# A change to a kernel

A Trainium2 kernel in raw Bass. Each change is traced through the code before it is run; then its result is given, and at the end why.

## The inputs

From the reference program:

~~~python
D_MODEL = 1024
BATCH = 1
SEQ = 256
DEPTH = 2
CHUNK = 64
Q_BLOCK = 128
NORM_EPS = 1e-6
MAX_STREAM_OFFSET = 4096
GDN_HEADS = 8
GDN_DK = 128
GDN_DV = 128
CONV_WIDTH = 4
GDN_QKV = 2 * GDN_HEADS * GDN_DK + GDN_HEADS * GDN_DV
GDN_Z = GDN_HEADS * GDN_DV
MLA_HEADS = 8
MLA_Q_LORA = 384
MLA_KV_LORA = 256
MLA_NOPE = 128
MLA_ROPE = 64
MLA_V = 128
MLA_QK_DIM = MLA_NOPE + MLA_ROPE
ROPE_BASE = 10000.0
D_FF = 4 * D_MODEL
N_BRANCHES = 2
PROJ_SIZES = (GDN_QKV, GDN_Z, GDN_HEADS, GDN_HEADS, MLA_Q_LORA, MLA_KV_LORA, MLA_ROPE, N_BRANCHES * D_MODEL)
PROJ_WIDTH = GDN_QKV + GDN_Z + 2 * GDN_HEADS + MLA_Q_LORA + MLA_KV_LORA + MLA_ROPE + N_BRANCHES * D_MODEL
kernel_name = "hybrid_gdn_mla_sandwich_trunk"
~~~

The reference program's inputs, by name, type and shape:

~~~text
x: float32 [1, 256, 1024]
positions: int32 [1, 256]
w_in: float32 [2, 1024, 6864]
conv_w: float32 [2, 4, 3072]
A_log: float32 [2, 8]
dt_bias: float32 [2, 8]
gdn_norm_w: float32 [2, 128]
q_a_norm_w: float32 [2, 384]
w_uq: float32 [2, 384, 1536]
kv_a_norm_w: float32 [2, 256]
w_ukv: float32 [2, 256, 2048]
w_branch_a: float32 [2, 1024, 1024]
w_branch_b: float32 [2, 1024, 1024]
w_out: float32 [2, 1024, 1024]
pre_mix_norm_w: float32 [2, 1024]
post_mix_norm_w: float32 [2, 1024]
pre_ffn_norm_w: float32 [2, 1024]
post_ffn_norm_w: float32 [2, 1024]
w_ff1: float32 [2, 1024, 4096]
w_ff2: float32 [2, 4096, 1024]
~~~

## The kernel

This version passes the check below. Parts that the changes do not touch are left out, as marked.

~~~python
from contextlib import ExitStack
import math
import numpy as np
import concourse.bass as bass
from concourse import mybir
F32 = mybir.dt.float32
F32R = mybir.dt.float32r
I32 = mybir.dt.int32
ALU = mybir.AluOpType
ACT = mybir.ActivationFunctionType
AX = mybir.AxisListType.X
P = 128
DEPTH, D, S = 2, 1024, 256
KD = D // P
# ... lines 15 to 20 left out
QKV = 3 * H * DK
FF = 4 * D
KF = FF // P
# ... lines 24 to 30 stand in the diff
GDN = KVA + KKV
# ... lines 32 to 38 stand in the diff
    for kind, count, pieces in (("v", 4, 2), ("q", 4, 2), ("k", 4, 2), ("lat", 3, 2), ("kn", 4, 0.5), ("vt", 4, 0.5),
                                ("uq", 6, 1), ("z", 4, 2), ("gate", 8, 2), ("ya", 4, 2), ("yb", 4, 2),
                                ("out", 4, 2), ("ff1", 16, 2), ("ff2", 4, 8)):
# ... lines 42 to 45 left out
JOBS, NPIECE = jobs_of_a_layer()
FIRST = {}
# ... lines 48 to 53 left out
def steps_through(n, job=False):
    if job:
        return sum(len(p) for _, _, p in JOBS[:n + 1])
# ... lines 57 to 63 left out
def schedule():
    o = [("start", 0), ("sq", 0), ("sq", 1), ("sqsum", 0), ("sq", 2), ("sq", 3), ("sqsum", 1), ("norm", 0)]
    late = []
    def job(kind, i, after=None):
        o.append(("job", FIRST[kind] + i))
        flush()
        if after:
            late.append((after, i))
    def flush():
        o.extend(late)
        late.clear()
# ... lines 75 to 106 left out
    o.append(("ktrans", 0))
    job("kn", 2)
    o += [("ktrans", 1), ("latn", 1)]
    job("kn", 3)
# ... lines 111 to 139 stand in the diff
            o.append(("pv", n - 1))
        o.append(("tr", n))
        if n + 2 < 6:
            o.append(("sc", n + 2))
# ... lines 144 to 173 left out
ORDER = schedule()
def build(nc, x_in, pos_in, w_in, ab_in, prm_in, cst_in, out):
    with ExitStack() as ctx:
# ... lines 177 to 185 left out
        def psum(name):
            return ctx.enter_context(nc.psum_tensor(name, [P, 512], F32))
# ... lines 188 to 191 left out
        cst = keep("cst", [P, NCST])
# ... lines 193 to 209 left out
        def ph(name, shape, kib, dtype=F32):
            assert R0 + kib * KIB + size(shape) <= nc.sbuf_usable_end, name
            return at(name, shape, dtype, R0 + int(kib * KIB))
        uh = ph("uh", [P, KD, S], 0, F32R)
        ul = ph("ul", [P, KD, S], 8, F32R)
# ... lines 215 to 220 left out
        LT = ph("LT", [P, 4, 4, P], 60)
        XT = ph("XT", [P, 4, 4, P], 68)
# ... lines 223 to 235 left out
        kr = ph("kr", [P, S], 119)
        krz = ph("krz", [P, 2, S], 84)
        vt = ph("vt", [P, NT, H, DK], 120)
# ... lines 239 to 246 stand in the diff
        st = ph("st", [P, H, DK], 56)
        vn1 = ph("vn1", [P, H, DK], 60)
        rr = ph("rr", [P, H, DK], 64)
# ... lines 250 to 264 left out
        fusq = ph("fusq", [P, KD, S], 24)
        fh = ph("fh", [P, KF, S], 16, F32R)
        fl = ph("fl", [P, KF, S], 48, F32R)
        fr = [ph(f"fr{i}", [P, 512], 80 + 2 * i) for i in range(4)]
# ... lines 269 to 279 stand in the diff
        def over_heads(ap, n):
            return ap.rearrange("p (a w) -> p a w", a=1).broadcast_to([P, n, ap.shape[1]])
        def along(ap, w):
            return ap.rearrange("p (n a) -> p n a", a=1).broadcast_to([P, ap.shape[1], w])
        def S_(name):
            return ctx.enter_context(nc.semaphore(name))
        loaded = [S_(f"loaded{i}") for i in range(RING)]
        s_tab, s_x, s_in, s_out = S_("s_tab"), S_("s_x"), S_("s_in"), S_("s_out")
        s_trig, s_trig_a = S_("s_trig"), S_("s_trig_a")
        hi_ready, lo_ready, steps_done = S_("hi_ready"), S_("lo_ready"), S_("steps_done")
        act_evac, dve_evac = S_("act_evac"), S_("dve_evac")
        rises_per_layer = {}
        def signal(name, rises):
            s = S_(name)
            rises_per_layer[s.name] = rises
            return s
# ... lines 296 to 305 left out
        tap0, dt_fut, dt_mm, dt_arg = (signal("tap0", 12), signal("dt_fut", 4), signal("dt_mm", 4), signal("dt_arg", 4))
        vtrans_mm, vtrans_out, nrm_sq, nrm_mm = (signal("vtrans_mm", 4), signal("vtrans_out", 4), signal("nrm_sq", 8), signal("nrm_mm", 8))
        nrm_r, nrm_out, lat_sq, lat_mm = (signal("nrm_r", 16), signal("nrm_out", 8), signal("lat_sq", 3), signal("lat_mm", 2))
        lat_r, lat_norm, lat_hi, lat_lo = (signal("lat_r", 4), signal("lat_norm", 2), signal("lat_hi", 2), signal("lat_lo", 2))
# ... lines 310 to 318 stand in the diff
        on_mm, on_r, on_o, on_z = (signal("on_mm", 4), signal("on_r", 8), signal("on_o", 4), signal("on_z", 4))
        on_hi, on_lo, qr_mm, qr_b = (signal("on_hi", 4), signal("on_lo", 4), signal("qr_mm", 2), signal("qr_b", 4))
        qr_out, sc_mm, sm_mask, sm_max = (signal("qr_out", 2), signal("sc_mm", 6), signal("sm_mask", 6), signal("sm_max", 6))
        sm_sub, sm_exp, sm_sum, sm_rec = (signal("sm_sub", 6), signal("sm_exp", 6), signal("sm_sum", 6), signal("sm_rec", 6))
# ... lines 323 to 328 left out
        def due(l, s, n):
            return l * rises_per_layer[s.name] + n
# ... lines 331 to 338 left out
        def piece_width(n):
            kind = next(k for k, _, p in JOBS if n in p)
            return KQ * 256 if kind == "uq" else PIECE
        def splits_wanted(j):
# ... lines 343 to 349 stand in the diff
        @block.sync
        def _(sp):
            sp.dma_start(pos_i[:], pos_in).then_inc(s_tab, 16)
            sp.dma_start(cst[:, C_FREQ:NCST], cst_in[:, C_FREQ:NCST]).then_inc(s_tab, 16)
            sp.dma_start(xT[:], x_in).then_inc(s_x, 16)
            sp.dma_start(prm_all[:], prm_in).then_inc(s_in, 16)
            sp.dma_start(cst[:, 0:C_FREQ], cst_in[:, 0:C_FREQ]).then_inc(s_in, 16)
            sp.dma_start(ab_all[:], ab_in).then_inc(s_in, 16)
            with sp.Fori(0, DEPTH * NPIECE // RING) as i:
                for s in range(RING):
                    sp.wait_ge(lo_ready, i * RING + s + 1)
                    sp.dma_start(raw[s][:], w_in[i * RING + s]).then_inc(loaded[s], 16)
# ... lines 362 to 368 left out
        def _(pe):
            mm = nc.tensor.matmul
            pe.sem_inc(steps_done, RING)
            def banks_free(l, j):
                if j >= 3:
                    by_act, n = evacs_through(j - 3)
                    if by_act:
                        pe.wait_ge(act_evac, l * NACT_EVAC + n)
                    else:
                        pe.wait_ge(dve_evac, l * NDVE_EVAC + n)
            def piece(l, n):
                pe.wait_ge(lo_ready, l * NPIECE + n + 1 + RING)
                return whi[n % RING], wlo[n % RING]
            def chunk_products(bank, n, k0, kcount, cols, ahi, alo, first, last, total_k, need=None):
                h_, l_ = whi[n % RING], wlo[n % RING]
                nch = cols // P
                for k in range(kcount):
                    if need is not None:
                        need(k0 + k)
                    for c in range(nch):
                        ws = slice(k * cols + c * P, k * cols + (c + 1) * P)
                        o_ = bank[:, c * S:(c + 1) * S]
                        is_first = first and k == 0 and c == 0
                        is_last = last and k == kcount - 1 and c == nch - 1
                        mm(o_, h_[:, ws], ahi[:, k0 + k, :], start=is_first, stop=False, skip_group_check=True)
# ... lines 394 to 408 stand in the diff
                elif kind in ("ya", "yb", "out"):
                    a_, b_ = {"ya": (oh, ol), "yb": (ah, al), "out": (hh, hl)}[kind]
                    if kind == "yb" and i == 0:
# ... lines 412 to 417 left out
                    for h_, n in enumerate(pieces):
                        piece(l, n)
                        r = chunk_products(bank, n, 4 * h_, 4, 256, a_, b_, h_ == 0, h_ == 1, KD, need)
                        r.then_inc(steps_done, 1)
                elif kind == "uq":
# ... lines 423 to 427 left out
                    r.then_inc(steps_done, 1)
# ... lines 429 to 509 left out
            def vtrans(l, i):
# ... lines 511 to 519 left out
            def nrm(l, i):
# ... lines 521 to 527 left out
            def latn(l, i):
# ... lines 529 to 542 left out
            def ktrans(l, half):
# ... lines 544 to 549 left out
            def decay(l, g):
# ... lines 551 to 556 left out
                else:
                    pe.wait_ge(dec_out, due(l, dec_out, 2 * (g - 1)))
                for e, h in enumerate(heads_of(g)):
                    cols = slice(e * P, (e + 1) * P)
                    ts_ = slice(g // 2 * P, (g // 2 + 1) * P)
# ... lines 562 to 606 stand in the diff
                r.then_inc(t_stm, 1)
            def t_ks(l, half):
                pe.wait_ge(t_sto, due(l, t_sto, half + 1))
# ... lines 610 to 613 left out
            def t_v1(l, half):
# ... lines 615 to 619 left out
            def t_o(l, half):
                pe.wait_ge(t_v1o, due(l, t_v1o, half + 1))
                pe.wait_ge(qd_out, due(l, qd_out, 2))
# ... lines 623 to 629 left out
            def onrm(l, i):
# ... lines 631 to 636 left out
            def qrope(l, i):
# ... lines 638 to 643 left out
            def sc(l, n):
# ... lines 645 to 659 left out
            def tr(l, n):
# ... lines 661 to 666 left out
            def pv(l, n):
# ... lines 668 to 679 left out
            def ysum(l, w):
                pe.wait_ge(y_add, due(l, y_add, 2 * w + 2))
                for n in range(2):
                    if n:
                        pe.wait_ge(y_sq, due(l, y_sq, 4 * w + 4))
                    for e in range(2):
# ... lines 686 to 693 stand in the diff
                for what, n in ORDER:
                    if what in do:
                        do[what](l, n)
        @block.scalar
        def _(act):
            A = nc.scalar.activation
            def copy(o_, i_):
                return A(o_, i_, ACT.Copy)
            def split_hi(l, n):
                s = n % RING
                w = piece_width(n)
                act.wait_ge(loaded[s], (l * (NPIECE // RING) + n // RING + 1) * 16)
                act.wait_ge(steps_done, l * NSTEP + steps_through(n - RING) + RING)
                copy(whi[s][:, 0:w], raw[s][:, 0:w]).then_inc(hi_ready, 1)
            def rsqrt(l, rises, n, out_, in_, scale, bias_exp):
                A(out_, in_, ACT.Ln, scale=scale, bias=eps_col).then_inc(rises, 1)
                act.wait_ge(rises, due(l, rises, 2 * n + 1))
                A(out_, out_, ACT.Exp, scale=-0.5, bias=bias_exp).then_inc(rises, 1)
# ... lines 712 to 717 left out
            def squares(l, _):
                for n in range(4, 8):
                    sq_(l, n)
            def norm(l, w):
# ... lines 722 to 732 left out
            def fsplit_x(l, _):
                for c in range(KD):
# ... lines 735 to 737 left out
                    A(fuh[:, c, :], xT[:, c, :], ACT.Identity,
                      scale=prm[:, PRE_FFN + c:PRE_FFN + c + 1]).then_inc(fu_hi, 1)
            def logits(l, _):
# ... lines 741 to 749 left out
            def job(l, j):
                kind, i, _ = JOBS[j]
                bank = dense[j % 3]
                if kind not in EVAC_BY_ACT and kind not in ("lat", "out", "ff2"):
                    return
                act.wait_ge(steps_done, products_done(l, j))
                pair = slice(2 * i, 2 * i + 2)
                if kind in ("v", "q", "k"):
                    n = j
                    dst, chunk0 = conv_place(n)
                    for c in range(2):
                        x_ = A(dst[:, 2 * (n % 4) + c, :], bank[:, c * S:(c + 1) * S], ACT.Identity,
                               scale=prm[:, CONV + 3 * (QKV // P) + chunk0 + c:CONV + 3 * (QKV // P) + chunk0 + c + 1])
                    x_.then_inc(tap0, 1)
                    if n >= 2:
                        act.wait_ge(conv_mid, due(l, conv_mid, 6 * (n - 1)))
                    copy(cb[n % 2][:], bank[:]).then_inc(act_evac, 1)
                elif kind == "lat":
                    if i < 2:
                        A(sq_kv[:] if i == 0 else sq_q[:, 0:512], bank[:], ACT.Square).then_inc(lat_sq, 1)
                    else:
                        A(sq_q[:, 512:768], bank[:, 0:S], ACT.Square).then_inc(lat_sq, 1)
                elif kind == "uq":
                    dst = qn[:, pair, :] if i < 4 else qr[:, 2 * (i - 4):2 * (i - 4) + 2, :]
                    copy(dst, bank[:]).then_inc(act_evac, 1)
                elif kind == "kn":
                    copy(kn[:, pair, :], bank[:]).then_inc(act_evac, 1)
                elif kind == "vt":
                    h0 = 4 * (i // 2)
                    copy(vt[:, i % 2, h0:h0 + 4, :], bank[:]).then_inc(act_evac, 1)
                elif kind == "z":
                    if i == 0:
                        act.wait_ge(qd_out, due(l, qd_out, 2))
                    A(zs[:, pair, :], bank[:], ACT.Silu).then_inc(act_evac, 1)
                elif kind in ("out", "ff2"):
                    w = kind == "ff2"
                    if i >= 2:
                        act.wait_ge(y_add, due(l, y_add, 2 * w + i - 1))
                    A(sq[min(i, 1)][:], bank[:], ACT.Square).then_inc(y_sq, 1)
# ... lines 789 to 792 left out
            def vtrans(l, i):
# ... lines 794 to 796 left out
            def lnexp(l, i):
                nc.scalar.preload_act_table_set("natural_log_exp_and_others")
                if i == 0:
                    act.wait_ge(gc_copied, due(l, gc_copied, 3))
                    A(sm[:, 11, :], sm[:, 9, :], ACT.Exp).then_inc(gc_exp, 1)
                    A(sm[:, 13, :], sm[:, 10, :], ACT.Exp).then_inc(gc_exp, 1)
            def nrm(l, i):
# ... lines 804 to 807 left out
                if i in (2, 3):
                    act.wait_ge(vtrans_mm, due(l, vtrans_mm, 4))
                    act.wait_ge(dt_arg, due(l, dt_arg, i + 1))
                    A(qd[:, 4 * (i - 2):4 * (i - 1), :], side[2 if i == 2 else 0][:], ACT.Exp).then_inc(dec_eg, 1)
            def decay(l, g):
                act.wait_ge(dt_arg, due(l, dt_arg, g + 1))
                A(DT[:, g], DT[:, g], ACT.Exp).then_inc(dec_exp, 1)
            def latn(l, n):
                act.wait_ge(lat_mm, due(l, lat_mm, n + 1))
                if n:
                    act.wait_ge(lat_norm, due(l, lat_norm, 1))
                rsqrt(l, lat_r, n, rl[:], side[4][:, 0:S], 1.0 / (QL if n else KVL), 0.0)
# ... lines 820 to 831 stand in the diff
            def t_o(l, half):
                hs = slice(4 * half, 4 * half + 4)
                act.wait_ge(t_om, due(l, t_om, half + 1))
                copy(oT[:, hs, 0:P], side[half][:])
                copy(oT[:, hs, P:2 * P], side[2 + half][:]).then_inc(t_oo, 1)
            def onrm(l, i):
# ... lines 838 to 841 left out
            def osplit(l, i):
                act.wait_ge(on_z, due(l, on_z, i + 1))
                copy(oh[:, 2 * i:2 * i + 2, :], oT[:, 2 * i:2 * i + 2, :]).then_inc(on_hi, 1)
            def sc(l, n):
                act.wait_ge(sm_sub, due(l, sm_sub, n + 1))
                A(E[n % 2][:], E[n % 2][:], ACT.Exp, scale=float((DK + ROPE) ** -0.5)).then_inc(sm_exp, 1)
            def tr(l, n):
# ... lines 849 to 851 left out
                copy(PT[n % 2][:], side[2][:]).then_inc(tr_out, 1)
            def pv(l, n):
# ... lines 854 to 856 left out
                copy(ah[:, hs[0]:hs[0] + nh, qt * P:(qt + 1) * P], side[3 + n % 2][:, 0:nh * P]).then_inc(pv_hi, 1)
            def sig(l, _):
                nc.scalar.preload_act_table(ACT.Sigmoid)
                act.wait_ge(dve_evac, l * NDVE_EVAC + evacs_through(FIRST["gate"] + 7)[1])
                flat = gates[:].rearrange("p b c s -> p (b c s)")
                for i in range(4):
                    part = flat[:, i * 1024:(i + 1) * 1024]
                    A(part, part, ACT.Sigmoid).then_inc(sig_done, 1)
                nc.scalar.preload_act_table_set("natural_log_exp_and_others")
            def hsplit(l, i):
                act.wait_ge(h_sum, due(l, h_sum, i + 1))
                copy(hh[:, 2 * i:2 * i + 2, :], hA[:, 2 * i:2 * i + 2, :]).then_inc(h_hi, 1)
            def post(l, w):
                act.wait_ge(y_mm, due(l, y_mm, w + 1))
                rsqrt(l, y_r, w, rn[0][:, 0:S], side[1][:, 0:S], 1.0 / D, 0.0)
            def fsplit(l, i):
# ... lines 873 to 879 stand in the diff
            act.wait_ge(s_trig, 20)
            A(sinT[:], ang[:, 1, :], ACT.Sin).then_inc(s_trig_a, 1)
            act.wait_ge(s_x, 16)
# ... lines 883 to 890 left out
        def _(dve):
            V = nc.vector
            TT, TS, STT = V.tensor_tensor, V.tensor_scalar, V.scalar_tensor_tensor
            dve.sem_inc(lo_ready, RING)
            dve.sem_inc(x_by_dve, 2)
# ... lines 896 to 910 left out
            def norm(l, w):
# ... lines 912 to 917 left out
                def low(c):
# ... lines 919 to 921 left out
                for c in range(4):
                    for e in (2 * c, 2 * c + 1):
                        x_ = STT(utmp[:, e, :], xT[:, e, :], col(PRE_MIX + e), rn[1][:, 0:S], ALU.mult, ALU.mult)
# ... lines 925 to 930 left out
            def ab(l, _):
                dve.wait_ge(ab_t, due(l, ab_t, 1))
                V.tensor_copy(abT[:], side[1][0:16, 0:S]).then_inc(ab_t_copied, 1)
            def logits(l, _):
# ... lines 935 to 963 left out
            def conv(l, n):
# ... lines 965 to 967 left out
                for back in range(1, 4):
                    for c in range(2):
                        m = 2 * (back - 1) + c
                        y_, x_ = dst[:, 2 * (n % 4) + c, back:], cb[n % 2][:, c, 0:S - back]
# ... lines 972 to 979 left out
            def nrm(l, i):
# ... lines 981 to 983 left out
            def latn(l, n):
# ... lines 985 to 999 left out
            def qrope(l, i):
# ... lines 1001 to 1003 left out
                TT(tmp, side[4][:].rearrange("p (c s) -> p c s", c=2), over_heads(sinT[:], 2), ALU.mult).then_inc(qr_b, 1)
                TT(q_, q_, over_heads(cosT[:], 2), ALU.mult).then_inc(qr_b, 1)
                dve.wait_ge(qr_b, due(l, qr_b, 2 * i + 2))
                TT(q_, q_, tmp, ALU.add).then_inc(qr_out, 1)
# ... lines 1008 to 1012 left out
            def ktrans(l, half):
# ... lines 1014 to 1017 left out
            def decay(l, g):
# ... lines 1019 to 1021 left out
                for e, h in enumerate(heads_of(g)):
                    beta = sm[:, 8, 16 * (g // 2) + 8 + h:16 * (g // 2) + 9 + h]
# ... lines 1024 to 1041 stand in the diff
                   ALU.mult).then_inc(t_v0o, 1)
            def t_v1(l, half):
                dve.wait_ge(t_v1m, due(l, t_v1m, half + 1))
                TT(vn1[:, 4 * half:4 * half + 4, :], heads4(side[2 + half][:]), along(small(8, 1, 4 * half, 8), P),
                   ALU.mult).then_inc(t_v1o, 1)
            def t_ks(l, half):
                hs = slice(4 * half, 4 * half + 4)
                dve.wait_ge(t_ksm, due(l, t_ksm, half + 1))
                TT(rr[:, hs, :], heads4(side[half][:]), along(small(11, 1, 4 * half), P), ALU.mult).then_inc(t_kst, 1)
                dve.wait_ge(t_kst, due(l, t_kst, half + 1))
                TT(rr[:, hs, :], vtok[:, 1, hs, :], rr[:, hs, :], ALU.subtract).then_inc(t_kso, 1)
            def onrm(l, i):
# ... lines 1054 to 1056 left out
            def osplit(l, i):
                p_ = slice(2 * i, 2 * i + 2)
                dve.wait_ge(on_hi, due(l, on_hi, i + 1))
                TT(ol[:, p_, :], oT[:, p_, :], f32(oh[:, p_, :]), ALU.subtract).then_inc(on_lo, 1)
            def sc(l, n):
# ... lines 1062 to 1064 left out
                mask = amask[:, P * (1 - qt):2 * P]
# ... lines 1066 to 1079 left out
            def pv(l, n):
# ... lines 1081 to 1083 left out
                where = (slice(None), slice(hs[0], hs[0] + nh), slice(qt * P, (qt + 1) * P))
                TT(al[where], side[3 + n % 2][:, 0:nh * P].rearrange("p (e c) -> p e c", e=nh), f32(ah[where]),
                   ALU.subtract).then_inc(pv_lo, 1)
            def job(l, j):
                kind, i, _ = JOBS[j]
                bank = dense[j % 3]
                if kind in EVAC_BY_ACT:
                    return
                dve.wait_ge(steps_done, products_done(l, j))
                pair = slice(2 * (i % 4), 2 * (i % 4) + 2)
                b2 = bank[:].rearrange("p (c s) -> p c s", c=2)
                if kind == "gate":
                    V.tensor_copy(gates[:, i // 4, pair, :], b2).then_inc(dve_evac, 1)
                elif kind == "ya":
                    dve.wait_ge(sig_done, due(l, sig_done, 4))
                    TT(hA[:, pair, :], b2, gates[:, 0, pair, :], ALU.mult).then_inc(dve_evac, 1)
                elif kind == "lat":
                    dve.wait_ge(lat_sq, due(l, lat_sq, i + 1))
                    for c in range(2 if i < 2 else 1):
                        x_ = TS(latT[:, 2 * i + c, :], bank[:, c * S:(c + 1) * S], col(KVA + c if i == 0 else QA + 2 * i - 2 + c),
                                None, ALU.mult)
                    if i == 2:
                        x_ = V.tensor_copy(krx[:], bank[:, S:2 * S])
                    x_.then_inc(dve_evac, 1)
                elif kind in ("out", "ff2"):
                    w = kind == "ff2"
                    dve.wait_ge(y_sq, due(l, y_sq, 4 * w + i + 1))
                    for c in range(2):
                        x_ = TS(yT[:, 2 * i + c, :], bank[:, c * S:(c + 1) * S], col((POST_FFN if w else POST_MIX) + 2 * i + c),
                                None, ALU.mult)
                    x_.then_inc(dve_evac, 1)
                elif kind == "yb":
                    TT(hB[i % 2][:].rearrange("p (c s) -> p c s", c=2), b2, gates[:, 1, pair, :],
                       ALU.mult).then_inc(dve_evac, 1)
                    dve.wait_ge(dve_evac, l * NDVE_EVAC + evacs_through(j)[1])
                    TT(hA[:, pair, :], hA[:, pair, :], hB[i % 2][:].rearrange("p (c s) -> p c s", c=2),
                       ALU.add).then_inc(h_sum, 1)
                elif kind == "ff1":
                    if i == 0:
                        dve.wait_ge(rnorm, due(l, rnorm, 4))
                    STT(fr[i % 4][:].rearrange("p (c s) -> p c s", c=2), b2, 0.0, over_heads(rn[1][:, 0:S], 2), ALU.max,
                        ALU.mult).then_inc(dve_evac, 1)
# ... lines 1126 to 1129 left out
            def post(l, w):
# ... lines 1131 to 1135 left out
                def add(c):
                    dve.wait_ge(y_scaled, due(l, y_scaled, 4 * w + c + 1))
                    pair = slice(2 * c, 2 * c + 2)
                    TT(xT[:, pair, :], xT[:, pair, :], yT[:, pair, :], ALU.add).then_inc(x_by_dve, 1)
                def low(c):
                    if w == 0:
                        x_pair = x_by_pool if c % 2 else x_by_dve
                        dve.wait_ge(x_pair, due(l, x_pair, 3 + c // 2))
                        for e in (2 * c, 2 * c + 1):
                            dve.wait_ge(fu_hi, due(l, fu_hi, e + 1))
                            STT(ful[:, e, :], xT[:, e, :], col(PRE_FFN + e), f32(fuh[:, e, :]), ALU.mult,
                                ALU.subtract).then_inc(fu_lo, 1)
# ... lines 1148 to 1155 left out
                low(2)
                low(3)
            def fsplit(l, i):
                dve.wait_ge(f_hi, due(l, f_hi, i + 1))
# ... lines 1160 to 1166 stand in the diff
            dve.wait_ge(s_tab, 2 * 16)
            n_ = [2]
            def step(ins):
# ... lines 1170 to 1200 left out
        def _(pool):
            G = nc.gpsimd.tensor_tensor
            def nrm(l, i):
# ... lines 1204 to 1207 left out
                G(sq[i % 2][:], src, src, ALU.mult).then_inc(nrm_sq, 1)
            def dt(l, g):
                pool.wait_ge(gc_copied, due(l, gc_copied, 1))
                gc_m = sm[:, 9, 16 * (g // 2) + 4 * (g % 2):16 * (g // 2) + 4 * (g % 2) + 4]
                G(DT[:, g], over_heads(future, 4), along(gc_m, P), ALU.subtract).then_inc(dt_fut, 1)
            def latn(l, n):
                if n == 1:
                    for half in range(2):
# ... lines 1216 to 1218 left out
                        G(qd[:, hs, :], qT[:, hs, P:2 * P], qd[:, hs, :], ALU.mult).then_inc(qd_out, 1)
            def squares(l, _):
                for c in (0, 4):
                    pool.wait_ge(squared, due(l, squared, 4 + c // 2 + 2))
                    G(fusq[:, c:c + 2, :], fusq[:, c:c + 2, :], fusq[:, c + 2:c + 4, :], ALU.add).then_inc(sq_sum_pool, 1)
            def yadd(l, n):
                pool.wait_ge(y_sq, due(l, y_sq, 4 * (n // 2) + n % 2 + 2))
# ... lines 1226 to 1236 stand in the diff
                if i >= 2:
                    pool.wait_ge(on_mm, due(l, on_mm, i - 1))
                G(sq[i % 2][:], src, src, ALU.mult).then_inc(on_sq, 1)
            def osplit(l, i):
                o_ = oT[:, 2 * i:2 * i + 2, :].rearrange("p c s -> p (c s)")
                pool.wait_ge(on_o, due(l, on_o, i + 1))
                pool.wait_ge(act_evac, l * NACT_EVAC + evacs_through(FIRST["z"] + 3)[1])
                G(o_, o_, zs[:, 2 * i:2 * i + 2, :].rearrange("p c s -> p (c s)"), ALU.mult).then_inc(on_z, 1)
            def fsplit(l, i):
                pool.wait_ge(dve_evac, l * NDVE_EVAC + evacs_through(FIRST["ff1"] + i)[1])
                G(fr[i % 4][:], fr[i % 4][:], fr[i % 4][:], ALU.mult).then_inc(f_sq, 1)
            def post(l, w):
                for c in (1, 3):
# ... lines 1250 to 1256 stand in the diff
            pool.sem_inc(x_by_pool, 2)
            with pool.Fori(0, DEPTH) as l:
                for what, n in ORDER:
                    if what in do:
                        do[what](l, n)
def constants():
    c = np.zeros((P, NCST), np.float32)
    i = np.arange(P)
# ... lines 1265 to 1274 stand in the diff
    freq = np.float32(10000.0) ** (-np.arange(0, ROPE, 2, dtype=np.float32) / np.float32(ROPE))
    c[:, C_FREQ] = freq[i % (ROPE // 2)]
    c[:, C_FREQ + 2] = i < ROPE
# ... lines 1278 to 1332 left out
        out.append(np.concatenate(cols, axis=1))
    return np.ascontiguousarray(np.stack(out, axis=1))
# ... lines 1335 to 1355 left out
~~~

## The check

Each version is built for the chip and then run in the instruction-level simulator with its race detector on. The run must end, and the outputs must be finite and agree with the reference within bounds. A version can fail by a data race, a semaphore race, a deadlock, NaN or inf, wrong values, a read of memory that it has not written, or a refusal by the build. The simulator fills memory that was never written with NaN and refuses most reads of bytes that still belong to an earlier tile. The race detector takes semaphore waits and drains, with what follows from them, as order. Queue order serves between TensorE's matmuls and transposes, except in the row-tile case below; on another engine it does not order a compute instruction's write after an earlier compute instruction's read, whatever the distance. It also counts as data races, when nothing orders them, two engines on one PSUM bank and 32-partition quadrant, reads included; two matmuls from different row tiles of one tiling mode into one bank and quadrant; and two Pool instructions in which different Q7 cores both read or both write the same 16 partitions, the cores being counted from each operand's start partition. A wait on an engine's compute instruction covers its earlier compute instructions. Most reads of SBUF or PSUM bytes last written under another tensor's name are refused, padding included.

## Change 1, to the kernel above

~~~diff
--- before.py
+++ after.py
@@ -24,7 +24,8 @@
 PIECE = 1024
 PI_BELOW = 3.1415925
 RING = 4
-SIZES = [2 ** i for i in range(1, 7)]
+QUAD = 32
+SIZES = [2, 4, 8, 16]
 PRE_MIX, POST_MIX, PRE_FFN, POST_FFN, CONV = 0, KD, 2 * KD, 3 * KD, 4 * KD
 QA = CONV + 4 * (QKV // P)
 KVA = QA + KQ
@@ -32,7 +33,7 @@
 ALOG = GDN + 1
 DTB = ALOG + H
 NPRM = DTB + H
-C_ID, C_UT, C_NEG, C_M1, C_LV, C_ONE, C_PERM, C_AM, C_FREQ = 0, 128, 256, 384, 512, 896, 1024, 1152, 1408
+C_ID, C_UT, C_NEG, C_M1, C_IQ, C_LV, C_ONE, C_PERM, C_AM, C_FREQ = 0, 128, 256, 384, 416, 448, 512, 640, 768, 1024
 NCST = C_FREQ + 4
 def jobs_of_a_layer():
     jobs, n = [], 0
@@ -111,29 +112,37 @@
     for g in range(4):
         o.append(("decay", g))
         job("vt", g)
-    for g in range(4):
-        o.append(("x1", g))
-        if g == 1:
-            job("uq", 0)
+    o += [("zero", 0), ("x1", 0)]
+    job("uq", 0)
+    def halves(kind, i):
+        o.append(("half", FIRST[kind] + i))
+        yield
+        job(kind, i)
+        yield
+    def fillers():
+        for i in range(1, 6):
+            job("uq", i)
+            if i >= 4:
+                late.append(("qrope", i - 4))
+            yield
+        for i in range(4):
+            yield from halves("z", i)
+        for i in range(2):
+            yield from halves("gate", i)
+    fill = fillers()
     for lv in range(len(SIZES)):
-        for step in ("lvP", "lvV", "lvT"):
-            for g in range(4):
-                o.append((step, lv * 4 + g))
-            if step == "lvP" and lv < 5:
-                job("uq", 1 + lv)
-                if lv >= 3:
-                    late.append(("qrope", lv - 3))
-    flush()
-    steps = ("t_v0", "t_st", "t_ks", "t_v1", "t_o")
-    for n, step in enumerate(steps):
+        for step in ("lvP", "lvV"):
+            o.append((step, lv))
+            next(fill)
+    for step in ("pairP", "pairV", "lastP", "lastV"):
+        o.append((step, 0))
+        next(fill)
+    for step in ("t_v0", "t_st", "t_ks", "t_v1", "t_o"):
         o += [(step, 0), (step, 1)]
-        if n < 4:
-            job("z", n)
-    o.append(("lnexp", 1))
-    job("gate", 0)
-    o += [("sc", 0), ("sc", 1), ("onrm", 0), ("onrm", 1)]
-    job("gate", 1)
-    o += [("onrm", 2), ("onrm", 3)]
+        next(fill)
+    for _ in fill:
+        pass
+    o += [("lnexp", 1), ("sc", 0), ("sc", 1), ("onrm", 0), ("onrm", 1), ("onrm", 2), ("onrm", 3)]
     for n in range(6):
         job("gate", 2 + n)
         if n:
@@ -239,8 +248,10 @@
         utmp = ph("utmp", [P, KD, S], 99)
         usq = ph("usq", [P, KD, S], 107)
         abT = ph("abT", [16, S], 116)
-        X = ph("X", [P, 4, 4, P], 52)
-        PB = ph("PB", [P, 4, 4, 64], 32)
+        Xq = ph("Xq", [P, 4, 4, QUAD], 52)
+        XTq = ph("XTq", [P, 4, 4, QUAD], 54)
+        PBq = ph("PBq", [P, 4, 4, QUAD], 56)
+        W64 = ph("W64", [P, 4, 4, 64], 32)
         qd = ph("qd", [P, H, P], 36)
         zs = ph("zs", [P, H, S], 16)
         vn0 = ph("vn0", [P, H, DK], 52)
@@ -269,11 +280,13 @@
         pos_i = ph("pos_i", [P, S], 0, I32)
         ang = ph("ang", [P, 4, S], 8)
         dense = [psum(f"dense{i}") for i in range(3)]
-        side = [psum(f"side{i}") for i in range(5)]
+        sides = ctx.enter_context(nc.psum_tensor("sides", [P, 5, 512], F32))
+        side = [sides[:, i, :] for i in range(5)]
         ident = cst[:, C_ID:C_ID + P]
         upto = cst[:, C_UT:C_UT + P]
         future = cst[:, C_NEG:C_NEG + P]
-        below1 = cst[:, C_M1:C_M1 + P]
+        minus_below1 = cst[:, C_M1:C_M1 + QUAD]
+        ident_q = cst[:, C_IQ:C_IQ + QUAD]
         ones = cst[:, C_ONE:C_ONE + P]
         perm = cst[:, C_PERM:C_PERM + P]
         amask = cst[:, C_AM:C_AM + S]
@@ -310,9 +323,13 @@
         kr_mm, kr_b, kr_out, ktrans_mm = (signal("kr_mm", 1), signal("kr_b", 3), signal("kr_out", 2), signal("ktrans_mm", 2))
         ktrans_out, dec_mm, dec_exp = (signal("ktrans_out", 2), signal("dec_mm", 4), signal("dec_exp", 4))
         dec_eg, dec_out, qd_out = (signal("dec_eg", 2), signal("dec_out", 8), signal("qd_out", 2))
-        x1_mask, x1_xt, x1_mm, x1_out = (signal("x1_mask", 4), signal("x1_xt", 4), signal("x1_mm", 4), signal("x1_out", 4))
-        lv_p, lv_p_out, lv_v = (signal("lv_p", 24), signal("lv_p_out", 24), signal("lv_v", 24))
-        lv_x, lv_t, lv_t_out = (signal("lv_x", 24), signal("lv_t", 24), signal("lv_t_out", 24))
+        x1_copied, x1_mask, x1_xt, x1_x = (signal("x1_copied", 4), signal("x1_mask", 1), signal("x1_xt", 1), signal("x1_x", 1))
+        lv_p, lv_p_out, lv_v, lv_x, lv_xt = (signal("lv_p", 4), signal("lv_p_out", 4), signal("lv_v", 4), signal("lv_x", 4),
+                                             signal("lv_xt", 4))
+        zero_turn, xt_zeroed, w_zeroed, xt_diag, w_diag = (signal("zero_turn", 4), signal("xt_zeroed", 3), signal("w_zeroed", 1), signal("xt_diag", 4), signal("w_diag", 2))
+        pair_p, pair_p_out, pair_v, pair_xt, pair_x = (signal("pair_p", 1), signal("pair_p_out", 1), signal("pair_v", 1),
+                                                       signal("pair_xt", 2), signal("pair_x", 1))
+        last_p, last_p_out, last_v, last_xt = (signal("last_p", 2), signal("last_p_out", 2), signal("last_v", 2), signal("last_xt", 2))
         t_v0m, t_v0o, t_stm, t_sto = (signal("t_v0m", 2), signal("t_v0o", 2), signal("t_stm", 2), signal("t_sto", 2))
         t_ksm, t_kst, t_kso, t_v1m = (signal("t_ksm", 2), signal("t_kst", 2), signal("t_kso", 2), signal("t_v1m", 2))
         t_v1o, t_om, t_oo, on_sq = (signal("t_v1o", 2), signal("t_om", 2), signal("t_oo", 2), signal("on_sq", 4))
@@ -343,7 +360,7 @@
             return NPIECE if j == NJOB - 1 else min(JOBS[j][2][-1] + RING, NPIECE)
         splits_at, seen = [], 0
         for what, n in ORDER:
-            goal = splits_wanted(n) if what == "job" else 2 if (what, n) == ("norm", 0) else seen
+            goal = splits_wanted(n) if what == "job" else min(JOBS[n][2][0] + RING, NPIECE) if what == "half" else 2 if (what, n) == ("norm", 0) else seen
             splits_at.append(range(seen, max(seen, goal)))
             seen = max(seen, goal)
         assert seen == NPIECE
@@ -394,15 +411,24 @@
                         mm(o_, h_[:, ws], alo[:, k0 + k, :], start=False, stop=False, skip_group_check=True)
                         x_ = mm(o_, l_[:, ws], ahi[:, k0 + k, :], start=False, stop=is_last, skip_group_check=True)
                 return x_
+            def half(l, j):
+                banks_free(l, j)
+                n = JOBS[j][2][0]
+                piece(l, n)
+                chunk_products(dense[j % 3], n, 0, 4, 256, uh, ul, True, False, KD).then_inc(steps_done, 1)
             def job(l, j):
                 kind, i, pieces = JOBS[j]
                 bank = dense[j % 3]
-                banks_free(l, j)
+                begun = ("half", j) in ORDER
+                if not begun:
+                    banks_free(l, j)
                 if kind in ("v", "q", "k", "z", "gate", "lat"):
                     def need(k):
                         if kind == "v" and i == 0:
                             pe.wait_ge(u_lo, due(l, u_lo, k // 2 + 1))
                     for h_, n in enumerate(pieces):
+                        if begun and h_ == 0:
+                            continue
                         piece(l, n)
                         r = chunk_products(bank, n, 4 * h_, 4, 256, uh, ul, h_ == 0, h_ == 1, KD, need)
                         r.then_inc(steps_done, 1)
@@ -562,45 +588,77 @@
                     mm(side[b_][:, cols], kT[:, h, ts_], kT[:, h, ts_], start=True, stop=True)
                     r = mm(side[b_ + 1][:, cols], kT[:, h, ts_], qT[:, h, ts_], start=True, stop=True)
                 r.then_inc(dec_mm, 1)
-            def x1(l, g):
-                pe.wait_ge(x1_xt, due(l, x1_xt, g + 1))
-                pe.wait_ge(dec_out, due(l, dec_out, 8))
-                for e in range(4):
-                    r = nc.tensor.transpose(side[g][:, e * P:(e + 1) * P], XT[:, g, e, :], ident)
-                r.then_inc(x1_mm, 1)
             def evens(ap, s):
                 return ap.rearrange("p (b two s) -> p b two s", two=2, s=s)[:, :, 0, :]
-            def lvP(l, i):
-                lv, g = divmod(i, 4)
-                s = SIZES[lv]
+            def quads():
+                for g in range(4):
+                    for r in range(4):
+                        for b in range(4):
+                            yield b, g, (b + r) % 4, slice(QUAD * b, QUAD * (b + 1))
+            def lvP(l, lv):
+                pe.wait_ge(s_in, 3 * 16)
                 if lv == 0:
-                    pe.wait_ge(x1_out, due(l, x1_out, g + 1))
+                    pe.wait_ge(x1_x, due(l, x1_x, 1))
                 else:
-                    pe.wait_ge(lv_t_out, due(l, lv_t_out, i - 3))
-                for e in range(4):
-                    r = mm(side[g][:, e * 64:(e + 1) * 64], LT[:, g, e, :], evens(X[:, g, e, :], s), start=True, stop=True)
+                    pe.wait_ge(lv_xt, due(l, lv_xt, lv))
+                for b, g, e, rows in quads():
+                    r = mm(side[e][rows, 16 * g:16 * (g + 1)], LT[rows, g, e, rows], evens(Xq[rows, e, g, :], SIZES[lv]),
+                           start=True, stop=True)
                 r.then_inc(lv_p, 1)
-            def lvV(l, i):
-                g = i % 4
-                pe.wait_ge(lv_p_out, due(l, lv_p_out, i + 1))
-                for e in range(4):
-                    r = mm(side[g][:, e * 64:(e + 1) * 64], XT[:, g, e, :], PB[:, g, e, :], start=True, stop=True)
+            def lvV(l, lv):
+                pe.wait_ge(s_in, 3 * 16)
+                pe.wait_ge(lv_p_out, due(l, lv_p_out, lv + 1))
+                for b, g, e, rows in quads():
+                    r = mm(side[e][rows, 16 * g:16 * (g + 1)], XTq[rows, e, g, :], PBq[rows, e, g, 0:16], start=True, stop=True)
                 r.then_inc(lv_v, 1)
-            def lvT(l, i):
-                g = i % 4
-                pe.wait_ge(lv_x, due(l, lv_x, i + 1))
-                for e in range(4):
-                    r = nc.tensor.transpose(side[g][:, e * P:(e + 1) * P], X[:, g, e, :], ident)
-                r.then_inc(lv_t, 1)
+            def pairP(l, _):
+                pe.wait_ge(s_in, 3 * 16)
+                pe.wait_ge(lv_x, due(l, lv_x, 4))
+                for g in range(4):
+                    for k in range(4):
+                        for p in range(2):
+                            e, up, low = (k + 2 * p) % 4, slice(64 * p, 64 * p + QUAD), slice(64 * p + QUAD, 64 * p + 64)
+                            r = mm(side[e][low, QUAD * g:QUAD * (g + 1)], LT[up, g, e, low], Xq[up, e, g, :], start=True, stop=True)
+                r.then_inc(pair_p, 1)
+            def pairV(l, _):
+                pe.wait_ge(s_in, 3 * 16)
+                pe.wait_ge(pair_p_out, due(l, pair_p_out, 1))
+                pe.wait_ge(lv_xt, due(l, lv_xt, 4))
+                for g in range(4):
+                    for k in range(4):
+                        for p in range(2):
+                            e, up, low = (k + 2 * p) % 4, slice(64 * p, 64 * p + QUAD), slice(64 * p + QUAD, 64 * p + 64)
+                            mm(side[e][up, QUAD * g:QUAD * (g + 1)], PBq[low, e, g, :], XTq[low, e, g, :], start=True, stop=True)
+                        e, low = (k + 1) % 4, slice(QUAD, 2 * QUAD)
+                        r = mm(side[e][low, P + QUAD * g:P + QUAD * (g + 1)], XTq[low, e, g, :], PBq[low, e, g, :],
+                               start=True, stop=True)
+                r.then_inc(pair_v, 1)
+            def lastP(l, _):
+                pe.wait_ge(s_in, 3 * 16)
+                pe.wait_ge(pair_xt, due(l, pair_xt, 2))
+                for t in range(2):
+                    for n in range(8):
+                        g, e = 2 * t + n // 4, n % 4
+                        r = mm(side[t][64:128, 64 * n:64 * (n + 1)], LT[0:64, g, e, 64:128], W64[0:64, g, e, :], start=True, stop=True)
+                    r.then_inc(last_p, 1)
+            def lastV(l, _):
+                for t in range(2):
+                    pe.wait_ge(s_in, 3 * 16)
+                    pe.wait_ge(last_p_out, due(l, last_p_out, t + 1))
+                    for n in range(8):
+                        g, e = 2 * t + n // 4, n % 4
+                        r = mm(side[2 + t][0:64, 64 * n:64 * (n + 1)], W64[64:128, g, e, :], XT[64:128, g, e, 64:128],
+                               start=True, stop=True)
+                    r.then_inc(last_v, 1)
             def t_v0(l, half):
-                pe.wait_ge(lv_t_out, due(l, lv_t_out, 20 + half + 1))
+                pe.wait_ge(last_xt, due(l, last_xt, 1))
                 for e in range(4):
                     r = mm(side[half][:, e * P:(e + 1) * P], XT[:, half, e, :], vtok[:, 0, 4 * half + e, :],
                            start=True, stop=True)
                 r.then_inc(t_v0m, 1)
             def t_st(l, half):
                 pe.wait_ge(t_v0o, due(l, t_v0o, half + 1))
-                pe.wait_ge(lv_t_out, due(l, lv_t_out, 22 + half + 1))
+                pe.wait_ge(last_xt, due(l, last_xt, 2))
                 for e in range(4):
                     h = 4 * half + e
                     r = mm(side[2 + half][:, e * P:(e + 1) * P], ktok[:, h, :], vn0[:, h, :], start=True, stop=True)
@@ -686,8 +744,8 @@
                         r = mm(side[1][:, 0:S], ones, sq[n][:, e * S:(e + 1) * S], start=(n == 0 and e == 0),
                                stop=(n == 1 and e == 1))
                 r.then_inc(y_mm, 1)
-            do = dict(norm=norm, ab=ab, logits=logits, dt=dt, job=job, gc=gc, vtrans=vtrans, nrm=nrm, latn=latn, ktrans=ktrans, decay=decay, x1=x1,
-                      lvP=lvP, lvV=lvV, lvT=lvT, t_v0=t_v0, t_st=t_st, t_ks=t_ks, t_v1=t_v1, t_o=t_o, onrm=onrm,
+            do = dict(norm=norm, ab=ab, logits=logits, dt=dt, job=job, gc=gc, vtrans=vtrans, nrm=nrm, latn=latn, ktrans=ktrans, decay=decay,
+                      lvP=lvP, lvV=lvV, pairP=pairP, pairV=pairV, lastP=lastP, lastV=lastV, half=half, t_v0=t_v0, t_st=t_st, t_ks=t_ks, t_v1=t_v1, t_o=t_o, onrm=onrm,
                       sc=sc, tr=tr, pv=pv, ysum=ysum, qrope=qrope)
             pe.wait_ge(s_in, 3 * 16)
             with pe.Fori(0, DEPTH) as l:
@@ -820,12 +878,42 @@
                 a_, b_ = (2, 5) if n else (0, 2)
                 act.wait_ge(lat_norm, due(l, lat_norm, n + 1))
                 copy(lath[:, a_:b_, :], latT[:, a_:b_, :]).then_inc(lat_hi, 1)
-            def x1(l, g):
-                act.wait_ge(x1_mm, due(l, x1_mm, g + 1))
-                copy(X[:, g], side[g][:]).then_inc(x1_out, 1)
-            def lvT(l, i):
-                act.wait_ge(lv_t, due(l, lv_t, i + 1))
-                copy(XT[:, i % 4], side[i % 4][:]).then_inc(lv_t_out, 1)
+            def by_e(ap):
+                return ap.rearrange("p g e c -> p e g c")
+            def x1(l, _):
+                act.wait_ge(dec_out, due(l, dec_out, 8))
+                for b in range(4):
+                    rows = slice(QUAD * b, QUAD * (b + 1))
+                    copy(XTq[rows], by_e(LT[rows, :, :, rows])).then_inc(x1_copied, 1)
+            def side_quads(rows, c0):
+                return sides[rows, 0:4, c0:c0 + 4 * QUAD].rearrange("p e (g c) -> p e g c", c=QUAD)
+            def pairP(l, _):
+                act.wait_ge(pair_p, due(l, pair_p, 1))
+                copy(PBq[:], side_quads(slice(0, P), 0)).then_inc(pair_p_out, 1)
+                act.wait_ge(w_zeroed, due(l, w_zeroed, 1))
+                act.wait_ge(xt_zeroed, due(l, xt_zeroed, 3))
+                act.wait_ge(lv_xt, due(l, lv_xt, 4))
+                for b in range(2):
+                    rows = slice(QUAD * b, QUAD * (b + 1))
+                    copy(by_e(W64[rows, :, :, rows]), Xq[rows]).then_inc(w_diag, 1)
+            def pairV(l, _):
+                act.wait_ge(pair_v, due(l, pair_v, 1))
+                A(by_e(W64[QUAD:2 * QUAD, :, :, 0:QUAD]), side_quads(slice(QUAD, 2 * QUAD), P), ACT.Copy, scale=-1.0).then_inc(pair_x, 1)
+                for p in range(2):
+                    up, low = slice(64 * p, 64 * p + QUAD), slice(64 * p + QUAD, 64 * p + 64)
+                    A(by_e(XT[up, :, :, low]), side_quads(up, 0), ACT.Copy, scale=-1.0).then_inc(pair_xt, 1)
+                for b in range(4):
+                    rows = slice(QUAD * b, QUAD * (b + 1))
+                    copy(by_e(XT[rows, :, :, rows]), XTq[rows]).then_inc(xt_diag, 1)
+            def lastP(l, _):
+                for t in range(2):
+                    act.wait_ge(last_p, due(l, last_p, t + 1))
+                    copy(W64[64:128, 2 * t:2 * t + 2], side[t][64:128, :].rearrange("p (g e c) -> p g e c", g=2, e=4)).then_inc(last_p_out, 1)
+            def lastV(l, _):
+                for t in range(2):
+                    act.wait_ge(last_v, due(l, last_v, t + 1))
+                    A(XT[0:64, 2 * t:2 * t + 2, :, 64:128], side[2 + t][0:64, :].rearrange("p (g e c) -> p g e c", g=2, e=4),
+                      ACT.Copy, scale=-1.0).then_inc(last_xt, 1)
             def t_st(l, half):
                 act.wait_ge(t_stm, due(l, t_stm, half + 1))
                 copy(st[:, 4 * half:4 * half + 4, :], side[2 + half][:]).then_inc(t_sto, 1)
@@ -873,7 +961,7 @@
                 act.wait_ge(f_sq, due(l, f_sq, i + 1))
                 copy(fh[:, 2 * i:2 * i + 2, :], fr[i % 4][:]).then_inc(f_hi, 1)
             do = dict(sq=sq_, squares=squares, norm=norm, fsplit_x=fsplit_x, logits=logits, job=job, silu=silu, vtrans=vtrans, lnexp=lnexp, nrm=nrm, latn=latn,
-                      decay=decay, x1=x1, lvT=lvT, t_st=t_st, t_o=t_o, onrm=onrm, osplit=osplit, sc=sc, tr=tr, pv=pv, sig=sig,
+                      decay=decay, x1=x1, pairP=pairP, pairV=pairV, lastP=lastP, lastV=lastV, t_st=t_st, t_o=t_o, onrm=onrm, osplit=osplit, sc=sc, tr=tr, pv=pv, sig=sig,
                       hsplit=hsplit, post=post, fsplit=fsplit)
             act.wait_ge(s_trig, 12)
             A(cosT[:], ang[:, 0, :], ACT.Sin).then_inc(s_trig_a, 1)
@@ -1024,18 +1112,28 @@
                     x_ = STT(LT[:, g, e, :], side[b_][:, e * P:(e + 1) * P], beta, DT[:, g, e, :], ALU.mult, ALU.mult)
                 x_.then_inc(dec_out, 1)
                 TT(AT[:, g], heads4(side[b_ + 1][:]), DT[:, g], ALU.mult).then_inc(dec_out, 1)
-            def lvP(l, i):
-                lv, g = divmod(i, 4)
-                mask = cst[:, C_LV + 64 * lv:C_LV + 64 * (lv + 1)]
-                dve.wait_ge(lv_p, due(l, lv_p, i + 1))
-                TT(PB[:, g], side[g][:, 0:256].rearrange("p (e c) -> p e c", e=4), over_heads(mask, 4),
-                   ALU.mult).then_inc(lv_p_out, 1)
-            def lvV(l, i):
-                lv, g = divmod(i, 4)
+            def x1(l, _):
+                def each(ap):
+                    return ap.rearrange("p (a b c) -> p a b c", a=1, b=1).broadcast_to([P, 4, 4, QUAD])
+                dve.wait_ge(x1_copied, due(l, x1_copied, 4))
+                TT(XTq[:], XTq[:], each(minus_below1), ALU.mult).then_inc(x1_mask, 1)
+                dve.wait_ge(x1_mask, due(l, x1_mask, 1))
+                TT(XTq[:], XTq[:], each(ident_q), ALU.add).then_inc(x1_xt, 1)
+                dve.wait_ge(x1_xt, due(l, x1_xt, 1))
+                V.transpose(flat(Xq), flat(XTq)).then_inc(x1_x, 1)
+            def flat(t):
+                return t[:].rearrange("p e g c -> p (e g c)")
+            def lvP(l, lv):
+                mask = cst[:, C_LV + 16 * lv:C_LV + 16 * (lv + 1)].rearrange("p (a b c) -> p a b c", a=1, b=1).broadcast_to([P, 4, 4, 16])
+                dve.wait_ge(lv_p, due(l, lv_p, lv + 1))
+                TT(PBq[:, :, :, 0:16], sides[:, 0:4, 0:64].rearrange("p e (g c) -> p e g c", g=4), mask, ALU.mult).then_inc(lv_p_out, 1)
+            def lvV(l, lv):
                 s = SIZES[lv]
-                dve.wait_ge(lv_v, due(l, lv_v, i + 1))
-                x_ = X[:, g].rearrange("p e (b two s) -> p (e b) two s", two=2, s=s)[:, :, 0, :]
-                TT(x_, x_, side[g][:, 0:256].rearrange("p (b s) -> p b s", s=s), ALU.subtract).then_inc(lv_x, 1)
+                dve.wait_ge(lv_v, due(l, lv_v, lv + 1))
+                x_ = Xq[:].rearrange("p e g (b two s) -> p e (g b) two s", two=2, s=s)[:, :, :, 0, :]
+                TT(x_, x_, sides[:, 0:4, 0:64].rearrange("p e (b s) -> p e b s", s=s), ALU.subtract).then_inc(lv_x, 1)
+                dve.wait_ge(lv_x, due(l, lv_x, lv + 1))
+                V.transpose(flat(XTq), flat(Xq)).then_inc(lv_xt, 1)
             def t_v0(l, half):
                 dve.wait_ge(t_v0m, due(l, t_v0m, half + 1))
                 TT(vn0[:, 4 * half:4 * half + 4, :], heads4(side[half][:]), along(small(8, 0, 4 * half, 8), P),
@@ -1160,7 +1258,7 @@
                 TT(fl[:, 2 * i:2 * i + 2, :], fr[i % 4][:].rearrange("p (c s) -> p c s", c=2),
                    f32(fh[:, 2 * i:2 * i + 2, :]), ALU.subtract).then_inc(f_lo, 1)
             do = dict(start=start, sqsum=sqsum, norm=norm, ab=ab, logits=logits, gc=gc, dt=dt, conv=conv, nrm=nrm, latn=latn, qrope=qrope, ktrans=ktrans,
-                      decay=decay, lvP=lvP, lvV=lvV, t_v0=t_v0, t_v1=t_v1, t_ks=t_ks, onrm=onrm, osplit=osplit, sc=sc, pv=pv, job=job,
+                      decay=decay, x1=x1, lvP=lvP, lvV=lvV, t_v0=t_v0, t_v1=t_v1, t_ks=t_ks, onrm=onrm, osplit=osplit, sc=sc, pv=pv, job=job,
                       hsplit=hsplit, post=post, fsplit=fsplit)
             V.memset(eps_col, EPS).then_inc(s_trig, 1)
             V.memset(lnscale_col, math.log(DK ** -0.5)).then_inc(s_trig, 1)
@@ -1226,11 +1324,20 @@
                 if n % 2:
                     pool.wait_ge(y_add, due(l, y_add, n))
                 G(sq[0][:], sq[0][:], sq[1][:], ALU.add).then_inc(y_add, 1)
-            def x1(l, g):
-                pool.wait_ge(dec_out, due(l, dec_out, 2 * g + 2))
-                G(XT[:, g], LT[:, g], over_heads(below1, 4), ALU.mult).then_inc(x1_mask, 1)
-                pool.wait_ge(x1_mask, due(l, x1_mask, g + 1))
-                G(XT[:, g], over_heads(ident, 4), XT[:, g], ALU.subtract).then_inc(x1_xt, 1)
+            def zero(l, _):
+                pool.wait_ge(qd_out, due(l, qd_out, 2))
+                pool.wait_ge(dec_out, due(l, dec_out, 1))
+                pool.wait_ge(vtrans_mm, due(l, vtrans_mm, 4))
+                pool.sem_inc(zero_turn, 1)
+                nc.gpsimd.memset(W64[0:QUAD, :, :, QUAD:2 * QUAD], 0.0).then_inc(w_zeroed, 1)
+                for b in range(1, 4):
+                    if b == 1:
+                        pool.wait_ge(w_zeroed, due(l, w_zeroed, 1))
+                    else:
+                        pool.wait_ge(xt_zeroed, due(l, xt_zeroed, b - 1))
+                    pool.sem_inc(zero_turn, 1)
+                    nc.gpsimd.memset(XT[QUAD * b:QUAD * (b + 1), :, :, 0:QUAD * b], 0.0).then_inc(xt_zeroed, 1)
+                pool.wait_ge(xt_zeroed, due(l, xt_zeroed, 3))
             def onrm(l, i):
                 src = oT[:, 2 * i:2 * i + 2, :].rearrange("p c s -> p (c s)")
                 pool.wait_ge(t_oo, due(l, t_oo, 2))
@@ -1250,7 +1357,7 @@
                     pair = slice(2 * c, 2 * c + 2)
                     pool.wait_ge(y_scaled, due(l, y_scaled, 4 * w + c + 1))
                     G(xT[:, pair, :], xT[:, pair, :], yT[:, pair, :], ALU.add).then_inc(x_by_pool, 1)
-            do = dict(squares=squares, yadd=yadd, nrm=nrm, dt=dt, latn=latn, x1=x1, onrm=onrm, osplit=osplit, fsplit=fsplit, post=post)
+            do = dict(squares=squares, yadd=yadd, nrm=nrm, dt=dt, latn=latn, zero=zero, onrm=onrm, osplit=osplit, fsplit=fsplit, post=post)
             pool.wait_ge(s_tab, 2 * 16)
             pool.wait_ge(s_x, 16)
             pool.wait_ge(s_in, 3 * 16)
@@ -1265,10 +1372,12 @@
     c[:, C_ID:C_ID + P] = np.eye(P)
     c[:, C_UT:C_UT + P] = i[:, None] <= i[None, :]
     c[:, C_NEG:C_NEG + P] = np.where(i[:, None] > i[None, :], -1e30, 0.0)
-    c[:, C_M1:C_M1 + P] = (i[None, :] % 2 == 1) & (i[:, None] == i[None, :] - 1)
+    q, r = i[:, None] % QUAD, np.arange(QUAD)
+    c[:, C_M1:C_M1 + QUAD] = np.where((r[None, :] % 2 == 1) & (q == r[None, :] - 1), -1.0, 0.0)
+    c[:, C_IQ:C_IQ + QUAD] = q == r[None, :]
     for lv, s in enumerate(SIZES):
-        pair_of_column = np.arange(64) // s
-        c[:, C_LV + 64 * lv:C_LV + 64 * (lv + 1)] = i[:, None] // s == 2 * pair_of_column[None, :] + 1
+        pair_of_column = np.arange(16) // s
+        c[:, C_LV + 16 * lv:C_LV + 16 * (lv + 1)] = q // s == 2 * pair_of_column[None, :] + 1
     c[:, C_ONE:C_ONE + P] = 1.0
     c[:, C_PERM:C_PERM + P] = i[:, None] == (i[None, :] ^ (ROPE // 2))
     c[:, C_AM + P:C_AM + 2 * P] = np.where(i[None, :] // CHUNK > i[:, None] // CHUNK, -1e30, 0.0)
~~~

### Trace

1. Hunks in order.
- Constants: SIZES becomes 2, 4, 8, 16; QUAD=32; a new cst layout.
- Schedule: zero, x1, the lv/pair/last steps, and z/gate jobs cut by "half".
- SBUF: Xq at 52, XTq at 54, PBq at 56, W64 at 32; X and PB go.
- PSUM: five side banks become one tensor `sides`.
- Semaphores: the x1_*, lv_*, pair_*, last_* and zero sets. splits_at gains "half".
- PE: half, job, lvP, lvV, pairP, pairV, lastP, lastV and new t_v0/t_st waits.
- ACT: x1, pair and last copies. DVE: x1, lvP, lvV with 32×32 transposes. Pool: memsets in place of masks. constants(): new masks.

2. cst columns: C_M1 384+32=416, C_IQ +32=448, C_LV + 4·16=512, ONE 640, PERM 768, AM +256=1024=C_FREQ. No overlap, and the writes in constants() use the same widths.

3. PSUM space: 3 dense banks + 5·512·4 B = 8 banks. Each `side[i]` is one whole bank.

4. SBUF: Xq, XTq and PBq are 4·4·32·4=2 KiB each, filling 52–58; LT starts at 60. W64 is 4 KiB, 32–36, ending at qd's start. vn0 (52–56) is written by DVE after t_v0m. PE reaches that after last_xt, which follows ACT's Xq and XTq reads on ACT. st (56–60) is written after t_stm, behind PE's PBq reads. vn1 and rr overwrite LT only in t_v1/t_ks, after lastP.

5. Schedule count: uq1..5 give 5 yields, z 8, gate 4, so 17. Calls to next: 8+4+5=17, so no StopIteration. qrope 0 is flushed at uq5 and qrope 1 at job z0, both after their uq.

6. Could "half" deadlock the ring? For first piece n its goal is n+4 splits, up to index n+3, waiting for piece n-1, an earlier step. The job's goal last+4 ends at index last+3, waiting for piece last-1, the half's own product. steps_done still rises once per piece. The bank wait moves into half. The group in dense[j%3] stays open across side matmuls, but a `start` clears only its own bank. No cycle appears.

7. Pool zero. Two Pool instructions whose cores differ on the same partitions need order when both read or both write there. XT[32:64] runs on cores 0 and 1, while the full-height qd multiply used cores 2 and 3 there. `pool.wait_ge(qd_out, ... 2)` closes that. dt is earlier, since qd needs dt_arg 4. Each memset waits for the previous one, and the last wait on xt_zeroed 3 precedes onrm. zero_turn has 4 rises and no waiter. W64 lies where vT may be; vtrans_mm 4 is waited for. Of what formerly held 68–76, `fl` (48–80) is printed and other lines are left out; this is not judged here.

8. x1. ACT copies four diagonal blocks after dec_out 8. DVE waits x1_copied 4, multiplies by -1 at (q, q+1), waits, adds identity, waits, transposes. The Trainium skill's Vector page says the DVE transpose works in independent 32×32 blocks; with c=32 innermost each quadrant and block stays in place, as wanted. All four blocks exist before the read.

9. lvP, lv=0, s=2. evens yields 8·2=16 columns; at s=16 it yields 1·16. Output is side[e][32b.., 16g..]. Row tile b writes only quadrant b, so no two row tiles share a bank and quadrant. The wait on x1_x follows dec_out 8, hence DVE's decay reads of PSUM. DVE masks into PBq[...,0:16]: mask q//s == 2·pair+1, correct for local rows. lvV computes X·PB in the same columns; DVE subtracts from the even blocks: gb·s = 32·2 at s=2 and 4·16 at s=16, both 64 per e. One PSUM input, three free dimensions. Reading several banks in one instruction is allowed by the advanced-details page.

10. Loop ordering: lvP at lv=1 waits lv_xt 1, past DVE's PSUM read. PBq is rewritten after lv_p, past PE's earlier lvV. Xq and XTq are rewritten after lv_v. At lv=3, lv_xt reaches 4, its declared rise.

11. pairP waits lv_x 4. Only DVE's transpose can still run; it reads Xq and writes XTq, while PE reads Xq and LT. Row tiles 0 and 2 write quadrants 1 and 3. ACT reads all quadrants, columns 0–127; quadrants 0 and 2 hold lvV or decay data, finite and written in `sides`. pairV then waits both pair_p_out and lv_xt 4.

12. pairV: row tile 1 writes quadrants 0 and 1, row tile 3 writes quadrant 2. Each quadrant has one row tile. PBᵀ·XT_low gives the up×low block and XTqᵀ·PB the low×up one; ACT negates both. ACT's Copy is given scale=-1.0; the skill states activation as func(scale·in+bias), so the sign is applied. Product columns 128–255 match side_quads(...,P).

13. W64[0:64] before lastP: two diagonal blocks (w_diag), the lower one (pair_x), the upper zero (w_zeroed, waited on ACT). PE's pair_xt 2 covers all. lastP writes side[t][64:128] from rows 0–63, eight blocks of 64 = 512 columns. ACT had finished its side reads by pair_xt 2.

14. lastV reads W64[64:128], written in full by ACT, and XT[64:128,64:128]: two diagonals, the (2,3) block and the zero of XT[96:128,0:96]. last_p_out follows xt_diag and xt_zeroed on ACT. Output is side[2+t][0:64], last read before pair_xt. The final copy fills XT[0:64,64:128], so every XT byte is written under XT.

15. t_v0 needs XT groups 0 and 1: last_xt 1 has t=0, g 0–1. Its banks 0 and 1 were read before last_p_out 2, which PE waited for. t_st waits last_xt 2, past ACT's reads of banks 2 and 3.

16. Moved jobs. zs (16–24) is written after steps_done of z0, past PE's decay reads of qT, and after qd_out 2. Silu still precedes lnexp 1. Gate 0 and 1 are now evacuated during t_ks to t_o; the address of `gates` is left out, so an overlap with tensors of those steps cannot be judged.

17. Rises: x1_copied 4, w_diag 2, xt_diag 4, pair_xt 2, pair_x 1, last_* 2, zero_turn 4, xt_zeroed 3; all match the increments, so layer 1 targets hold. Operand starts are 0, 32, 64 or 96, legal for PE tiles.

18. Weighing: no printed line gives a failure. The riskiest new access is the row-tiled writes into shared side banks, closed by one row tile per quadrant in each step and the waits on lv_x, lv_xt, pair_p_out and pair_xt between steps. The remaining risk is the earlier gate evacuation over unseen addresses. The forecast is a pass.

Verdict before the run: it passes the check (chance of passing: 77 in 100).

### Result

The version passed the check. It also gave the right result on a Trainium2 chip.

## Why change 1 passed

A near version failed with a data race:

~~~text
RaceCondition: Serialization hazard (Pool instruction with Q7 core 2 writing SBUF partitions 32-47 then Pool instruction with Q7 core 0 writing SBUF partitions 32-47): the earlier instruction is Pool instruction #19 and engine Pool is only synchronized with Pool instructions through #17 when the current instruction issues; two Q7 cores both reading, or both writing, the same 16 SBUF partitions at the same time can corrupt data and hang the Pool engine (seen on trn2 hardware). Make the Pool engine wait for the earlier instruction's completion before it issues the current one.
Earlier instruction:
[cut]
~~~

From that version to this one (the hunks that bear on the fault; 7 others are left out):

~~~diff
--- before.py
+++ after.py
@@ -1325,9 +1326,17 @@
                 G(sq[0][:], sq[0][:], sq[1][:], ALU.add).then_inc(y_add, 1)
             def zero(l, _):
+                pool.wait_ge(qd_out, due(l, qd_out, 2))
                 pool.wait_ge(dec_out, due(l, dec_out, 1))
                 pool.wait_ge(vtrans_mm, due(l, vtrans_mm, 4))
+                pool.sem_inc(zero_turn, 1)
                 nc.gpsimd.memset(W64[0:QUAD, :, :, QUAD:2 * QUAD], 0.0).then_inc(w_zeroed, 1)
                 for b in range(1, 4):
+                    if b == 1:
+                        pool.wait_ge(w_zeroed, due(l, w_zeroed, 1))
+                    else:
+                        pool.wait_ge(xt_zeroed, due(l, xt_zeroed, b - 1))
+                    pool.sem_inc(zero_turn, 1)
                     nc.gpsimd.memset(XT[QUAD * b:QUAD * (b + 1), :, :, 0:QUAD * b], 0.0).then_inc(xt_zeroed, 1)
+                pool.wait_ge(xt_zeroed, due(l, xt_zeroed, 3))
             def onrm(l, i):
                 src = oT[:, 2 * i:2 * i + 2, :].rearrange("p c s -> p (c s)")
~~~

The change adds Pool memsets that do not start at partition 0. `memset(XT[QUAD * b:QUAD * (b + 1), :, :, 0:QUAD * b], 0.0)` with b=1 puts core 0 on partitions 32-47, while a full-height Pool multiply puts core 2 there. The decisive rule comes from the message: two Q7 cores writing the same 16 partitions need a completion wait between the instructions. The Trainium skill's GPSIMD page agrees that consecutive Pool instructions are no barrier between cores.

The near version stopped on this pattern, core 2 and then core 0, with Pool synchronized through #17 and not #19. The message's operands are cut. The earlier instruction is likely the second `G(qd[:, hs, :], ...)` in `latn`, and the later one the b=1 memset. The `W64` memset covers only partitions 0-31, so it is not the writer of 32-47. In `zero`, the near version waited only for `dec_out` and `vtrans_mm`.

The passing version opens with `pool.wait_ge(qd_out, due(l, qd_out, 2))`, which covers that multiply. Its last `pool.wait_ge(xt_zeroed, due(l, xt_zeroed, 3))` does the same for the later full-height `onrm` multiplies. The four memsets cover disjoint partitions (0-31, 32-63, 64-95, 96-127), so the waits between them close no shared-core pair. Which single added wait would suffice was not run.

The trace in hindsight. The forecast was right. Step 7 decided it: it set cores 0 and 1 of the `XT[32:64]` memset against cores 2 and 3 of the full-height qd multiply, and closed the pair with the `qd_out` wait. It also named the closing `xt_zeroed` wait before `onrm`.

One step has false words. Step 11 says "Only DVE's transpose can still run", but the Pool memsets of `XT` and ACT's evacuations may run too; they do not touch what `pairP` reads or writes.

Step 18 ranked the shared side banks as riskiest, while the near version broke on Pool cores. Steps 7 and 16 left open the former holder of 68–76 and the address of `gates`; the pass settles both for the simulator.

To carry over. When a change adds Pool instructions whose operands start above partition 0, count the Q7 cores from each start. Find a completion wait against the full-height Pool instructions before and after them.
